# A change to a kernel

A Trainium2 kernel in Tile. Each change is traced through the code before it is run; then its result is given, and at the end why.

## The inputs

From the reference program:

~~~python
D_MODEL = 1024
BATCH = 1
SEQ = 256
DEPTH = 1
HEAD_DIM = 64
N_MOBA_HEADS = 8
N_FOX_HEADS = 8
MOBA_WIDTH = N_MOBA_HEADS * HEAD_DIM
FOX_WIDTH = N_FOX_HEADS * HEAD_DIM
MOBA_BLOCK = 256
MOBA_TOPK = 3
Q_CHUNK = 128
ROPE_THETA = 500000.0
ROPE_DIM = HEAD_DIM // 4
D_FF = 11 * D_MODEL // 4
CONV_WIDTH = 3
NORM_EPS = 1e-6
N_BRANCH = 2
NEG_INF = -1e30
IN_SPLITS = (MOBA_WIDTH, MOBA_WIDTH, MOBA_WIDTH, FOX_WIDTH, FOX_WIDTH, FOX_WIDTH, N_FOX_HEADS, N_BRANCH * D_MODEL)
IN_COLS = sum(IN_SPLITS)
kernel_name = "hybrid_moba_fox_gated_convffn"
_drawn_inputs = setup_inputs
def setup_inputs(seed: int = 0) -> dict:
    key = jax.random.key(seed)
    ks = jax.random.split(key, 18)
    f32 = jnp.float32
    def nrm(k, shape, scale):
        return jax.random.normal(k, shape, f32) * scale
    def gain(k, shape):
        return 1.0 + 0.02 * jax.random.normal(k, shape, f32)
    return {
        "x": nrm(ks[0], (BATCH, SEQ, D_MODEL), 1.0),
        "attn_norm_g": gain(ks[1], (DEPTH, D_MODEL)),
        "w_in": nrm(ks[2], (DEPTH, D_MODEL, IN_COLS), D_MODEL ** -0.5),
        "b_forget": nrm(ks[3], (DEPTH, N_FOX_HEADS), 0.1),
        "b_gate": nrm(ks[4], (DEPTH, N_BRANCH, D_MODEL), 0.1),
        "moba_q_norm_g": gain(ks[5], (DEPTH, HEAD_DIM)),
        "moba_k_norm_g": gain(ks[6], (DEPTH, HEAD_DIM)),
        "fox_q_norm_g": gain(ks[7], (DEPTH, HEAD_DIM)),
        "fox_k_norm_g": gain(ks[8], (DEPTH, HEAD_DIM)),
        "w_branch_moba": nrm(ks[9], (DEPTH, MOBA_WIDTH, D_MODEL), MOBA_WIDTH ** -0.5),
        "w_branch_fox": nrm(ks[10], (DEPTH, FOX_WIDTH, D_MODEL), FOX_WIDTH ** -0.5),
        "w_out": nrm(ks[11], (DEPTH, D_MODEL, D_MODEL), D_MODEL ** -0.5),
        "ffn_norm_g": gain(ks[12], (DEPTH, D_MODEL)),
        "w_ffn_up": nrm(ks[13], (DEPTH, D_MODEL, 2 * D_FF), D_MODEL ** -0.5),
        "ffn_conv_w": nrm(ks[14], (DEPTH, CONV_WIDTH, D_FF), CONV_WIDTH ** -0.5),
        "ffn_conv_b": nrm(ks[15], (DEPTH, D_FF), 0.02),
        "w_ffn_down": nrm(ks[16], (DEPTH, D_FF, D_MODEL), D_FF ** -0.5),
    }
def setup_inputs(seed=0):
    import zlib
    import numpy as np
    out = dict(_drawn_inputs(seed))
    spreads = {}
    factors = {'attn_norm_g': 4.832,
     'b_forget': 3.153,
     'b_gate': 3.687,
     'moba_q_norm_g': 8.0,
     'moba_k_norm_g': 8.0,
     'fox_q_norm_g': 8.0,
     'fox_k_norm_g': 8.0,
     'ffn_norm_g': 4.056,
     'ffn_conv_b': 5.646}
    for name, (base, spread) in spreads.items():
        noise = np.random.default_rng([zlib.crc32(name.encode()), seed]).standard_normal(out[name].shape)
        drawn = base * np.exp(spread * noise) if base else spread * noise
        out[name] = __import__('jax').numpy.asarray(drawn.astype(out[name].dtype))
    for name, factor in factors.items():
        out[name] = (out[name] * factor).astype(out[name].dtype)
    return out
~~~

## The kernel

This version passes the check below.

~~~python
from contextlib import ExitStack
import numpy as np
import concourse.bass as bass
import concourse.tile as tile
from concourse import mybir
from concourse._compat import with_exitstack
F32 = mybir.dt.float32
F32R = mybir.dt.float32r
BF16 = mybir.dt.bfloat16
AF = mybir.ActivationFunctionType
ALU = mybir.AluOpType
AX = mybir.AxisListType
PSUM = bass.MemoryType.PSUM
DRAM = bass.MemoryType.DRAM
P = 128
S = 256
NT = 2
D = 1024
KT = D // P
HD = 64
NH = 8
W4 = 512
DFF = 2816
NF = DFF // P
EPS = 1e-6
BIG = 1e30
HALF = 8
RB, HB, AHEAD = 3, 6, 5
NWARM = 9
SOON = 45
GAPS = (160, 96)
QUARTERS = ((0, 1), (3, 2))
HX = S + 8
HEADW = HX + 2 * W4
C_G2, C_BG, C_CW, C_CB, C_QG, C_BF, C_GR = 0, 8, 24, 90, 112, 116, 124
C_END = 156
@with_exitstack
def decoder_block(ctx, tc, a, out):
    nc = tc.nc
    sb = ctx.enter_context(tc.tile_pool(name="sb", bufs=1))
    ps = ctx.enter_context(tc.tile_pool(name="ps", bufs=1, space=PSUM))
    dr = ctx.enter_context(tc.tile_pool(name="dr", bufs=1, space=DRAM))
    ctx.enter_context(tc.manual_schedule(engines={mybir.EngineType.PE}))
    def T(shape, tag, bufs=1, dt=F32):
        return sb.tile(shape, dt, tag=tag, bufs=bufs, name=tag)
    def flip(a):
        return a.rearrange("p (h c) -> p h c", h=2)[:, ::-1]
    def bank():
        return ps.tile([P, 512], F32, tag="bank", bufs=8, name="bank")
    def gap(tag, n):
        nc.gpsimd.memset(T([P, n // 4], tag), 0.0)
    def T16(n, tag, dt=F32R):
        t = T([P, n * S + 64], tag, 1, dt)
        return t[:, 4:4 + n * S].rearrange("p (k t) -> p k t", k=n)
    gap("gap0", GAPS[0])
    for tag in ("whi", "wlo"):
        T([P, 1088], tag, HB, F32R)
    gap("gap1", GAPS[1])
    for tag in ("xh", "xl", "oh", "ol"):
        T16(KT, tag)
    for tag in ("qT", "kT", "aT"):
        T16(4, tag)
    nc.scalar.preload_act_table_set("natural_log_exp_and_others")
    chunks = [("qkv", m, h) for m in range(4) for h in range(2)]
    chunks += [("wg", c) for c in range(KT)]
    chunks += [("wb", c) for c in range(4)]
    chunks += [("wo", c) for c in range(4)]
    for j in range(NF // 2):
        chunks += [("wu", 2 * j), ("wu", 2 * j + 1)]
        if j > 0:
            chunks.append(("wd", j - 1))
    chunks.append(("wd", NF // 2 - 1))
    units = [(("head", k), 0) for k in range(KT)] + [(c, h) for c in chunks for h in range(2)]
    pos = {u: i for i, u in enumerate(units)}
    split = {}
    loads = {}
    rs_done = []
    state = {"next": 0, "raw": None}
    def after(i, j):
        tc.add_manual_dep(i.ins, j.ins.name, mybir.DependencyInfo(mybir.DependencyClass.NoSync, mybir.DependencyReason.DATA), reason="order")
    def load(upto):
        while state["next"] <= min(upto, len(units) - 1):
            c, h = units[state["next"]]
            if c[0] == "head":
                k = c[1]
                if k < 2:
                    raw = gates[:, 4 * k:4 * k + 4].rearrange("p a b t -> p (a b t)")
                    for s0, s1 in ((0, HX + W4), (HX + W4, HEADW)):
                        loads[c] = nc.sync.dma_start(raw[:, s0:s1], a["head"][k][:, s0:s1])
                    x, g, raw = raw[:, 0:S], raw[:, S:S + 1], raw[:, HX:HEADW]
                    nc.gpsimd.tensor_copy(xT[:, k], x)
                else:
                    if k % 2 == 0:
                        state["raw"] = T([P, 2048], "raw", RB)
                    raw = state["raw"][:, k % 2 * 1024:(k % 2 + 1) * 1024]
                    x, g = xT[:, k], g1[:, k:k + 1]
                    nc.sync.dma_start(x, a["head"][k][:, 0:S])
                    loads[c] = nc.sync.dma_start(raw, a["head"][k][:, HX:HEADW])
                xlo = split_x(k, x, g)
                at, n = 44, 2 if k < 2 else 1
            else:
                at, n = 44 if c[0] == "qkv" else 0, 1
                if h == 0:
                    src = a[c[0]]
                    for j in c[1:]:
                        src = src[j]
                    state["raw"] = T([P, 2048], "raw", RB)
                    loads[c] = nc.sync.dma_start(state["raw"], src)
                raw = state["raw"][:, h * 1024:(h + 1) * 1024]
            hi = T([P, 1088], "whi", HB, F32R)[:, at:at + 1024]
            lo = T([P, 1088], "wlo", HB, F32R)[:, at:at + 1024]
            w = 1024 // n
            for j in range(n):
                s = slice(j * w, (j + 1) * w)
                i = nc.scalar.activation(hi[:, s], raw[:, s], AF.Copy)
                d = nc.vector.tensor_tensor(lo[:, s], raw[:, s], hi[:, s].bitcast(F32), op=ALU.subtract)
                if (c, h) == (("qkv", 0, 1), 0):
                    after(i, rs_done[0])
                    after(d, rs_done[1])
                if c[0] == "head" and j == 0:
                    after(d, xlo)
            if c[0] == "head":
                square_x(k, x, i)
            split[c, h] = (hi, lo)
            state["next"] += 1
    def use(c, h):
        load(min(pos[c, h] + AHEAD, KT + 1) if c[0] == "head" else pos[c, h] + AHEAD)
        return split.pop((c, h))
    gates = T([P, KT, 2, S], "gates")
    sm = T([P, C_END], "sm")
    g1 = T([P, KT], "g1")
    nc.scalar.dma_start(g1, a["g1"])
    def col(c, n=1):
        return sm[:, c:c + n]
    xT = T([P, KT, S], "xT")
    xh = T16(KT, "xh")
    xl = T16(KT, "xl")
    xss = T([P, 2, S], "xss")
    xsq = []
    def split_x(k, x, g):
        if k < 2:
            nc.vector.tensor_scalar_mul(xh[:, k], x, g)
        else:
            nc.scalar.activation(xh[:, k], x, AF.Copy, scale=g)
        return nc.vector.scalar_tensor_tensor(xl[:, k], x, g, xh[:, k].bitcast(F32), op0=ALU.mult, op1=ALU.subtract)
    def square_x(k, x, i):
        sq = T([P, 512], "sq", 2)[:, 0:S]
        after(nc.scalar.activation(sq, x, AF.Square), i)
        if k == 1:
            nc.gpsimd.tensor_tensor(xss[:, 1], xsq[0], sq, op=ALU.add)
        elif k > 1:
            nc.gpsimd.tensor_tensor(xss[:, k % 2], xss[:, (k + 1) % 2], sq, op=ALU.add)
        xsq.append(sq)
    warm = nc.const_aps.tensor(1.0, (P, 512), BF16)
    wp = bank()
    for j in range(NWARM):
        nc.tensor.matmul(wp, warm[:, 0:P], warm, start=True, stop=True)
    load(5)
    ones1 = T([P, 1], "ones1")
    nc.vector.memset(ones1, 1.0)
    cst = T([P, 840], "cst")
    ident = cst[:, 0:128]
    ones = cst[:, 256:384]
    mask3 = cst[:, 384:768]
    cos2 = cst[:, 768:832].rearrange("p (t c) -> p t c", t=NT)
    sel = cst[:, 832:840]
    wfr = T([P, KT, NH], "wfr")
    wfg = T([P, KT, 32], "wfg")
    nc.gpsimd.memset(wfg, 0.0)
    gq = T([P, 2], "gq")
    def tables():
        for t, n in ((sm, "smalls"), (cst, "consts"), (wfr, "wf")):
            after(nc.sync.dma_start(t, a[n]), loads["head", KT - 1])
        nc.gpsimd.memset(sel_wide.bitcast(F32), 0.0)
        nc.gpsimd.tensor_copy(sel_wide[:, 0:NH], sel)
        nc.vector.tensor_scalar_mul(gq, sm[:, C_QG:C_QG + 4:2], -HD ** -0.5)
        nc.vector.tensor_tensor(wfg[:, :, 0:NH], wfr, g1[:, :, None].to_broadcast([P, KT, NH]), op=ALU.mult)
    def rsqrt_mean(dst, ss, n, shape, tag, bufs=2):
        w = T([P, 3] + shape, tag, bufs)
        v, y, t = w[:, 0], w[:, 1], w[:, 2]
        nc.vector.tensor_scalar(v, ss, 1.0 / n, EPS, op0=ALU.mult, op1=ALU.add)
        i = nc.scalar.activation(t, v, AF.Ln), nc.scalar.activation(y, t, AF.Exp, scale=-0.5)
        nc.vector.scalar_tensor_tensor(t, v, -0.5, y, op0=ALU.mult, op1=ALU.mult)
        nc.vector.tensor_tensor(t, t, y, op=ALU.mult)
        d = nc.vector.scalar_tensor_tensor(dst, t, 1.5, y, op0=ALU.add, op1=ALU.mult)
        return i + (d,)
    rsw = T([P, 32], "rsw")
    nc.gpsimd.memset(rsw, 0.0)
    rs = rsw[:, 0:NT]
    rsB = T([P, S], "rsB")
    rope = []
    flat = T16(4, "aT")
    sel_wide = flat[:, 2, 0:P]
    def norm1():
        ssp = bank()
        for t in range(NT):
            nc.tensor.matmul(ssp[:, t:t + 1], xss[:, 1, t * P:(t + 1) * P], ones1, start=True, stop=True)
        rs_done.extend(rsqrt_mean(rs, ssp[:, 0:NT], D, [NT], "rsv")[1:])
        rsT = T([P, 32], "rsT")
        nc.vector.transpose(rsT, rsw)
        rd = dr.tile([NT, P], F32, name="rd")
        for t in range(NT):
            nc.gpsimd.dma_start(rd[t].rearrange("(i p) -> i p", p=32), rsT[t:P:32])
        nc.gpsimd.dma_start(rsB, bass.AP(tensor=rd.tensor, offset=rd.offset, ap=[[0, P], [1, S]]))
        for i in range(2):
            gr = sm[:, C_GR + 16 * i:C_GR + 16 * (i + 1)][:, None, :].to_broadcast([P, NT, 16])
            rc = T([P, NT, 16], f"rc{i}")
            rsn = T([P, NT, 16], f"rsn{i}")
            nc.vector.tensor_tensor(rc, cos2[:, :, 0:16], gr, op=ALU.mult)
            nc.vector.tensor_tensor(rsn, cos2[:, :, 16:32], gr, op=ALU.mult)
            rope.append((rc, rsn))
    V = T([P, NT, 2 * W4], "V")
    def project_qk(k, pts):
        wh, wl = use(("head", k), 0)
        for m, pt in enumerate(pts):
            rh, rl = wh[:, m * W4:(m + 1) * W4], wl[:, m * W4:(m + 1) * W4]
            for i, (lhs, rhs) in enumerate(((xh, rh), (xl, rh), (xh, rl))):
                for t in range(NT):
                    nc.tensor.matmul(pt[t], lhs[:, k, t * P:(t + 1) * P], rhs, start=(k == 0 and i == 0), stop=(k == KT - 1 and i == 2))
    def project(m, pt, h, between=None):
        for hh in range(2):
            if hh and between:
                between()
            wh, wl = use(("qkv", m - 2, h), hh)
            turns = [(k2, i, t) for k2 in range(2) for i in range(3) for t in range(NT)]
            if h == 0 and hh == 0:
                turns.sort(key=lambda x: x[2])
            for k2, i, t in turns:
                k = 4 * h + 2 * hh + k2
                c = slice(k2 * 512, (k2 + 1) * 512)
                lhs, rhs = ((xh, wh), (xl, wh), (xh, wl))[i]
                nc.tensor.matmul(pt[t], lhs[:, k, t * P:(t + 1) * P], rhs[:, c], start=(k == 0 and i == 0), stop=(k == KT - 1 and i == 2))
    def finish_v(pt, m):
        c = slice(m * W4, (m + 1) * W4)
        nc.scalar.activation(V[:, 0, c], pt[0], AF.Copy, scale=rs[:, 0:1])
        for r, q in (halves, halves[::-1]):
            nc.scalar.activation(V[r, 1, c], pt[1][q], AF.Copy, scale=rs[q, 1:2])
    def finish_qk(br, pts):
        n = len(pts)
        ss = T([P, 2, NT, NH], "ss", 2)[:, 0:n]
        for m, (isk, pt) in enumerate(pts):
            for t in range(NT):
                sq = T([P, W4], "sq", 2)
                nc.scalar.activation(sq, pt[t], AF.Square, scale=rs[:, t:t + 1])
                nc.vector.tensor_reduce(ss[:, m, t], sq.rearrange("p (h d) -> p h d", h=NH), axis=AX.X, op=ALU.add)
        f = T([P, 2, NT, NH], "qf", 2)[:, 0:n]
        rsqrt_mean(f.rearrange("p m t h -> p (m t h)"), ss.rearrange("p m t h -> p (m t h)"), HD, [n * NT * NH], "qfv")
        nc.vector.tensor_tensor(f, f, rs[:, None, :, None].to_broadcast([P, n, NT, NH]), op=ALU.mult)
        qns = []
        for m, (isk, pt) in enumerate(pts):
            qn = T([P, NT, NH, HD], "qn", 2)
            qns.append(qn)
            for t in range(NT):
                nc.vector.tensor_tensor(qn[:, t], pt[t].rearrange("p (h d) -> p h d", h=NH),
                                        f[:, m, t, :, None].to_broadcast([P, NH, HD]), op=ALU.mult)
            if br == 0:
                rc, rsn = rope[isk]
                p1 = T([P, NT, NH, 16], "p1", 1)
                p2 = T([P, NT, NH, 16], "p2", 1)
                x16 = qn[:, :, :, 0:16]
                nc.vector.tensor_tensor(p1, x16, rc[:, :, None, :].to_broadcast([P, NT, NH, 16]), op=ALU.mult)
                nc.vector.tensor_tensor(p2, x16, rsn[:, :, None, :].to_broadcast([P, NT, NH, 16]), op=ALU.mult)
                nc.vector.tensor_tensor(qn[:, :, :, 0:8], p1[:, :, :, 0:8], p2[:, :, :, 8:16], op=ALU.add)
                nc.vector.tensor_tensor(qn[:, :, :, 8:16], p1[:, :, :, 8:16], p2[:, :, :, 0:8], op=ALU.add)
        return qns
    qT = T16(4, "qT", F32)
    kT = T16(4, "kT", F32)
    halves = (slice(0, HD), slice(HD, P))
    def turn_qk(qn, br, isk):
        g = col(C_QG + 2 * br + 1) if isk else gq[:, br:br + 1]
        tp = banks()
        for t in range(NT):
            for b in range(4):
                for h, r in enumerate(halves):
                    src = qn[r, t, 2 * b:2 * b + 2].rearrange("p h d -> p (h d)")
                    nc.tensor.transpose(tp[h][:, (4 * t + b) * HD:(4 * t + b + 1) * HD], src, ident[r, r])
        dst = (kT if isk else qT).rearrange("p b (m c) -> p m b c", m=4)
        places = (slice(2, 0, -1), slice(3, None, -3)) if isk else (slice(0, 4, 2), slice(1, 4, 2))
        for h in range(2):
            src = tp[h].rearrange("p (t b c) -> p t b c", t=NT, b=4)
            nc.scalar.activation(dst[:, places[h]], src, AF.Copy, scale=g)
    bias = T([P, NH, 384], "bias")
    cc = T([P, NT, NH], "cc")
    cW = T([32, S], "cW")
    nc.gpsimd.memset(cW, 0.0)
    cT = cW[0:NH]
    cU = T([32, S], "cU")
    fg = {}
    def forget_a():
        fp = bank()
        for k in range(KT):
            r = slice(32 * (k % 4), 32 * (k % 4 + 1))
            nc.tensor.matmul(fp[r, :S], wfg[:, k], xT[:, k], start=(k < 4), stop=(k >= 4))
        nc.scalar.activation(flat[:, 0], fp[:, :S], AF.Copy)
        nc.vector.tensor_tensor(flat[:, 1], fp[:, :S], flat[:, 0].bitcast(F32), op=ALU.subtract)
    def row(i):
        return gates[:NH, i // 2, i % 2]
    def forget_b():
        ft = bank()[:, 0:S]
        for i in range(2):
            nc.tensor.matmul(ft, sel_wide, flat[:, i], start=(i == 0), stop=(i == 1))
        nc.vector.tensor_tensor(row(1), ft[:NH], rsB[:NH], op=ALU.mult)
    def forget_chain(done):
        bf = col(C_BF)[:NH]
        z, az, e, u, l, d, r = (row(i) for i in range(1, 8))
        nc.scalar.activation(az, z, AF.Abs, bias=bf)
        nc.scalar.activation(e, az, AF.Exp, scale=-1.0)
        nc.vector.tensor_scalar_add(u, e, 1.0)
        nc.scalar.activation(l, u, AF.Ln)
        nc.scalar.activation(r, l, AF.Exp, scale=-1.0)
        nc.vector.scalar_tensor_tensor(d, u, -1.0, e, op0=ALU.add, op1=ALU.subtract)
        nc.gpsimd.tensor_tensor(d, d, r, op=ALU.mult)
        nc.gpsimd.tensor_tensor(l, l, d, op=ALU.subtract)
        nc.vector.tensor_scalar(z, z, bf, 0.0, op0=ALU.add, op1=ALU.min)
        nc.gpsimd.tensor_tensor(z, z, l, op=ALU.subtract)
        scan = nc.vector.tensor_tensor_scan(cT, nc.const_aps.tensor(1.0, (NH, S), F32), z, 0.0, ALU.mult, ALU.add)
        after(scan, done)
        cd = dr.tile([NH, S], F32, name="cd")
        nc.gpsimd.dma_start(cd, cT)
        cB = gates[:, 4:].rearrange("p a b t -> p (a b) t")
        nc.gpsimd.dma_start(cB, bass.AP(tensor=cd.tensor, offset=cd.offset, ap=[[0, P], [S, NH], [1, S]]))
        fg.update(cB=cB)
        nc.vector.transpose(cU, cW)
        turned = cU.rearrange("p (i h) -> p i h", h=32)
        for i in range(4):
            step = 6 if i < 2 else 2
            nc.gpsimd.tensor_copy(cc[32 * i:32 * (i + 1)], turned[:, i:i + step + 1:step, 0:NH])
    def forget_bias(done):
        for j, (kb, t) in enumerate([(0, 0), (1, 1), (0, 1)]):
            dst = bias[:, :, j * P:(j + 1) * P]
            src = fg["cB"][:, :, kb * P:(kb + 1) * P]
            if kb:
                d4, src = (v.rearrange("p n (h c) -> p n h c", h=2) for v in (dst, src))
                i = nc.vector.tensor_tensor(d4, src[:, :, ::-1], cc[:, t, :, None, None].to_broadcast([P, NH, 2, HD]), op=ALU.subtract)
                after(i, done)
            else:
                i = nc.vector.tensor_tensor(dst, src, cc[:, t, :, None].to_broadcast([P, NH, P]), op=ALU.subtract)
                after(i, done)
            if j != 2:
                nc.vector.tensor_tensor(dst, dst, mask3[:, None, j * P:(j + 1) * P].to_broadcast([P, NH, P]), op=ALU.add)
    oh = T16(KT, "oh")
    ol = T16(KT, "ol")
    probs = {}
    last_exp = []
    def scores(br):
        sps = [banks() for _ in range(3)]
        at = [((0, 0), (0, P)), ((0, 3 * P), (1, 0)), ((2, 0), (1, S)), ((2, P), (2, S))]
        def piece(n, t, j):
            b, o = at[n][t]
            return sps[b][j][:, o:o + (t + 1) * P]
        for n, pair in enumerate(range(4)):
            for t in range(NT):
                for c, q in enumerate(QUARTERS[t]):
                    seen, unseen = (slice(0, (q + 1) * HD), slice((q + 1) * HD, P)) if t == 0 else (slice((3 - q) * HD, S), slice(0, (3 - q) * HD))
                    keys = slice(seen.start + (1 - t) * P, seen.stop + (1 - t) * P)
                    for j, r in enumerate(halves):
                        nc.tensor.matmul(piece(n, t, j)[halves[c], seen], qT[r, pair, q * HD:(q + 1) * HD], kT[r, pair, keys], start=True, stop=True)
                    if q % 2 == 0:
                        for j, r in enumerate(halves):
                            nc.tensor.matmul(piece(n, t, j)[halves[c], unseen], warm[r, 0:HD], warm[r, 0:HD], start=True, stop=True)
        return [[[piece(n, t, j) for t in range(NT)] for j in range(2)] for n in range(4)]
    def softmax(br, pair, sps):
        s = T([P, 2, 384], "s", 4)
        nm = T([P, 2, 2], "nm", 4)
        l = T([P, 2, 2], "l", 4)
        for j in range(2):
            h = 2 * pair + j
            sp = sps[j]
            for i, c in enumerate((slice(0, 128), slice(128, 384))):
                nc.vector.tensor_tensor_reduce(s[:, j, c], sp[i], mask3[:, c] if br == 0 else bias[:, h, c],
                                               scale=1.0, scalar=3e38, op0=ALU.add, op1=ALU.min, accum_out=nm[:, j, i:i + 1])
            for i, c in enumerate((slice(0, 128), slice(128, 384))):
                last_exp[:] = [nc.scalar.activation(s[:, j, c], s[:, j, c], AF.Exp, scale=-1.0, bias=nm[:, j, i:i + 1], accum_out=l[:, j, i:i + 1])]
        r = T([P, 2, 2], "r", 4)
        nc.vector.reciprocal(r, l)
        for j in range(2):
            for i, c in enumerate((slice(0, 128), slice(128, 384))):
                n = nc.vector.tensor_scalar_mul(s[:, j, c], s[:, j, c], r[:, j, i:i + 1])
        probs[br, pair] = s
        return n
    def turn(br):
        pT = T([P, 4, 2, 384], "pT")
        tps = [banks() for _ in range(3)]
        for g in range(24):
            pair, j, b = g // 6, g // 3 % 2, g % 3
            s = probs[br, pair]
            for h, r in enumerate(halves):
                nc.tensor.transpose(tps[g // 8][h][:, g % 8 * HD:(g % 8 + 1) * HD], s[r, j, b * P:(b + 1) * P], ident[r, r])
        dst = pT.rearrange("p q j (b h c) -> p h (q j b) c", b=3, h=2)
        for i in range(3):
            for h in range(2):
                nc.scalar.activation(dst[:, h, 8 * i:8 * i + 8], tps[i][h].rearrange("p (g c) -> p g c", g=8), AF.Copy)
        for pair in range(4):
            probs[br, pair] = pT[:, pair]
    def values(br):
        ops = banks()
        o4 = [o.rearrange("p (h b t) -> p h b t", h=2, b=4) for o in ops]
        def product(o, r, k, b, c, pair, j, start, stop):
            vc = br * W4 + (2 * pair + j) * HD
            p = probs[br, pair][:, j, b * P:(b + 1) * P]
            p = flip(p) if b else p.rearrange("p (h c) -> p h c", h=2)
            nc.tensor.matmul(o, V[r, k, vc:vc + HD], p[r, c], start=start, stop=stop)
        one, two, both, full = slice(0, 1), slice(1, 2), slice(0, 2), slice(0, P)
        for i, k, b, c in ((0, 0, 0, two), (1, 0, 2, both), (1, 1, 1, two)):
            for pair in range(4):
                for j, m in enumerate(halves):
                    product(o4[i][m, c, pair], full, k, b, c, pair, j, b != 1 and pair == 0, False)
        for pair in range(4):
            for j, m in enumerate(halves):
                product(o4[0][m, 0, pair], halves[0], 0, 0, one, pair, j, False, pair == 3)
                product(o4[1][m, 0, pair], halves[1], 1, 1, one, pair, j, False, pair == 3)
        b = slice(4 * br, 4 * br + 4)
        for i in range(2):
            h, l = (v[:, b, i * P:(i + 1) * P].rearrange("p b (h t) -> p h b t", h=2) for v in (oh, ol))
            nc.scalar.activation(h, o4[i], AF.Copy)
            nc.vector.tensor_tensor(l, o4[i], h.bitcast(F32), op=ALU.subtract)
    def twin(kind, c, dst, mh, ml, late=False, between=None):
        for h in range(2):
            wh, wl = use((kind, c), h)
            turns = [(i, k4) for k4 in range(4) for i in range(2)] if late and h else [(i, k4) for i in range(2) for k4 in range(4)]
            for i, k4 in turns:
                o = dst[:, i * S:(i + 1) * S]
                k = 4 * h + k4
                w = slice(k4 * 256 + i * P, k4 * 256 + (i + 1) * P)
                nc.tensor.matmul(o, wh[:, w], mh[:, k], start=(k == 0 and i == 0), stop=False)
                nc.tensor.matmul(o, wh[:, w], ml[:, k], start=False, stop=False)
                nc.tensor.matmul(o, wl[:, w], mh[:, k], start=False, stop=(k == KT - 1 and i == 1))
                if h and between and (i, k4) == turns[0]:
                    between()
    def gate(c):
        gp = bank()
        twin("wg", c, gp, xh, xl)
        nc.vector.tensor_tensor(gates[:, c], gp.rearrange("p (b t) -> p b t", b=2), rsB[:, None, :].to_broadcast([P, 2, S]), op=ALU.mult)
    def gate_sigmoid(c):
        for br in range(2):
            i = nc.scalar.activation(gates[:, c, br], gates[:, c, br], AF.Sigmoid, bias=col(C_BG + br * KT + c))
            after(i, last_exp[0])
        return i
    def soon():
        return tc.high_priority(offset=SOON)
    def banks():
        return [bank() for _ in range(NT)]
    pq, pk, pv = banks(), banks(), banks()
    for k in range(KT):
        project_qk(k, (pq, pk))
        if k == 2:
            tables()
    with soon():
        norm1()
        qn, kn = finish_qk(0, ((0, pq), (1, pk)))
    project(2, pv, 0)
    project(2, pv, 1)
    finish_v(pv, 0)
    pq, pk = banks(), banks()
    project(3, pq, 0)
    project(3, pq, 1)
    with soon():
        forget_a()
    turn_qk(qn, 0, 0)
    turn_qk(kn, 0, 1)
    with soon():
        qn, = finish_qk(1, ((0, pq),))
    def between():
        with soon():
            forget_b()
    project(4, pk, 0, between)
    with soon():
        sps = scores(0)
        for pair in range(2):
            done = softmax(0, pair, sps[pair])
    forget_chain(done)
    project(4, pk, 1)
    with soon():
        kn, = finish_qk(1, ((1, pk),))
    for pair in range(2, 4):
        done = softmax(0, pair, sps[pair])
    pv = banks()
    project(5, pv, 0)
    project(5, pv, 1)
    finish_v(pv, 1)
    gate(0)
    with soon():
        forget_bias(done)
    turn(0)
    gate(1)
    values(0)
    turn_qk(qn, 1, 0)
    turn_qk(kn, 1, 1)
    gate(2)
    with soon():
        for pair, sp in enumerate(scores(1)):
            softmax(1, pair, sp)
    gate(3)
    gate(4)
    gate(5)
    gate(6)
    turn(1)
    gate(7)
    values(1)
    sig = [gate_sigmoid(c) for c in range(KT)]
    tables = [nc.scalar.preload_act_table_set("natural_log_exp_and_others")]
    for i in sig:
        after(tables[0], i)
    mh = T16(KT, "xh")
    ml = T16(KT, "xl")
    for c in range(4):
        bp = banks()
        for br in range(2):
            wh, wl = use(("wb", c), br)
            for j in range(2):
                o = bp[j][:, br * S:(br + 1) * S]
                for k in range(4):
                    w = slice(k * 256 + j * P, k * 256 + (j + 1) * P)
                    nc.tensor.matmul(o, wh[:, w], oh[:, 4 * br + k], start=(k == 0), stop=False)
                    nc.tensor.matmul(o, wh[:, w], ol[:, 4 * br + k], start=False, stop=False)
                    nc.tensor.matmul(o, wl[:, w], oh[:, 4 * br + k], start=False, stop=(k == 3))
        for j in range(2):
            b = 2 * c + j
            m2 = T([P, 2, S], "sq", 2)
            nc.vector.tensor_tensor(m2, bp[j].rearrange("p (b t) -> p b t", b=2), gates[:, b], op=ALU.mult)
            nc.vector.tensor_tensor(m2[:, 0], m2[:, 0], m2[:, 1], op=ALU.add)
            nc.scalar.activation(mh[:, b], m2[:, 0], AF.Copy)
            nc.vector.tensor_tensor(ml[:, b], m2[:, 0], mh[:, b].bitcast(F32), op=ALU.subtract)
    hh = T16(KT, "oh")
    hl = T16(KT, "ol")
    acc = [bank() for _ in range(4)]
    x1 = xT
    sqs = T([P, S], "sqs")
    for c in range(4):
        for h in range(2):
            wh, wl = use(("wo", c), h)
            j = 2 * (c % 2) + h
            for i in range(2):
                o = acc[j][:, i * S:(i + 1) * S]
                for k4 in range(4):
                    k = 4 * (c // 2) + k4
                    w = slice(k4 * 256 + i * P, k4 * 256 + (i + 1) * P)
                    nc.tensor.matmul(o, wh[:, w], mh[:, k], start=(k == 0 and i == 0), stop=False)
                    nc.tensor.matmul(o, wh[:, w], ml[:, k], start=False, stop=False)
                    nc.tensor.matmul(o, wl[:, w], mh[:, k], start=False, stop=(k == KT - 1 and i == 1))
            if c >= 2:
                xx = x1[:, 2 * j:2 * j + 2]
                nc.vector.tensor_tensor(xx, acc[j].rearrange("p (b t) -> p b t", b=2), xx, op=ALU.add)
                for b in (2 * j, 2 * j + 1):
                    g = col(C_G2 + b)
                    nc.scalar.activation(hh[:, b], x1[:, b], AF.Copy, scale=g)
                    nc.vector.scalar_tensor_tensor(hl[:, b], x1[:, b], g, hh[:, b].bitcast(F32), op0=ALU.mult, op1=ALU.subtract)
                sq = T([P, 2, S], "sq", 2)
                nc.scalar.activation(sq, xx, AF.Square)
                if j == 0:
                    nc.gpsimd.tensor_tensor(sqs, sq[:, 0], sq[:, 1], op=ALU.add)
                else:
                    nc.gpsimd.tensor_tensor(sqs, sqs, sq[:, 0], op=ALU.add)
                    nc.gpsimd.tensor_tensor(sqs, sqs, sq[:, 1], op=ALU.add)
    sqr = T([P, NH, 384], "bias", 1, F32R)
    sqh, sql, ones_r = sqr[:, 0, 0:S], sqr[:, 1, 0:S], sqr[:, 2, 0:P]
    nc.gpsimd.tensor_copy(ones_r, ones)
    nc.scalar.activation(sqh, sqs, AF.Copy)
    nc.gpsimd.tensor_tensor(sql, sqs, sqh.bitcast(F32), op=ALU.subtract)
    sp = bank()
    rs2 = T([P, S], "rs2")
    acts = {}
    def up(f):
        up_ = bank()
        twin("wu", f, up_, hh, hl, f == 0, norm2 if f == 1 else None)
        return up_
    def norm2():
        nc.tensor.matmul(sp[:, 0:S], ones_r, sqh, start=True, stop=False)
        nc.tensor.matmul(sp[:, 0:S], ones_r, sql, start=False, stop=True)
        i = rsqrt_mean(rs2, sp[:, 0:S], D, [S], "s", 4)
        after(i[0], tables[0])
        tables.append(nc.scalar.preload_act_table_set("silu_and_others"))
        after(tables[1], i[1])
    def finish_up(f, up_):
        ev = T([P, 2, S], "sq", 2)
        nc.vector.tensor_tensor(ev, up_.rearrange("p (b t) -> p b t", b=2), rs2[:, None, :].to_broadcast([P, 2, S]), op=ALU.mult)
        u, g = ev[:, 0], ev[:, 1]
        w = T([P, 3, S], "s", 4)
        cv, sl, av = w[:, 0], w[:, 1], w[:, 2]
        nc.scalar.activation(cv, g, AF.Identity, scale=col(C_CW + 2 * NF + f), bias=col(C_CB + f))
        nc.vector.scalar_tensor_tensor(cv[:, 1:], g[:, 0:S - 1], col(C_CW + NF + f), cv[:, 1:], op0=ALU.mult, op1=ALU.add)
        nc.vector.scalar_tensor_tensor(cv[:, 2:], g[:, 0:S - 2], col(C_CW + f), cv[:, 2:], op0=ALU.mult, op1=ALU.add)
        i = nc.scalar.activation(sl, cv, AF.Silu)
        if f < 2:
            after(i, tables[1])
        nc.vector.tensor_tensor(av, u, sl, op=ALU.mult)
        if f % 2 == 0:
            acts[f // 2] = T16(4, ("qT", "kT", "aT")[f // 2 % 3])
        ah, al = acts[f // 2][:, f % 2], acts[f // 2][:, 2 + f % 2]
        nc.scalar.activation(ah, av, AF.Copy)
        nc.vector.tensor_tensor(al, av, ah.bitcast(F32), op=ALU.subtract)
    acc = [bank() for _ in range(5)]
    yy = T([P, KT, S], "gates")
    def down(p):
        ac = acts.pop(p)
        last = p == NF // 2 - 1
        w2 = [use(("wd", p), h) for h in range(2)]
        order = [(h, d) for d in ((0, 1), (2, 3), (4, 5), (6,), (7,)) for h in range(2)] if last else [(h, (d,)) for h in range(2) for d in range(KT)]
        for h, ds in order:
            wh, wl = w2[h]
            ah, al = ac[:, h], ac[:, 2 + h]
            for d in ds:
                b = 4 if d == 7 else d // 2
                c = d % 2 if d < 6 else 0
                o = acc[b][:, c * S:(c + 1) * S]
                w = slice(d * P, (d + 1) * P)
                nc.tensor.matmul(o, wh[:, w], ah, start=(p == 0 and h == 0 and c == 0), stop=False)
                nc.tensor.matmul(o, wh[:, w], al, start=False, stop=False)
                nc.tensor.matmul(o, wl[:, w], ah, start=False, stop=(last and h == 1 and d == ds[-1]))
            if last and h == 1:
                n = len(ds)
                y = yy[:, ds[0]:ds[0] + n]
                nc.vector.tensor_tensor(y, acc[b][:, 0:n * S].rearrange("p (b t) -> p b t", b=n), x1[:, ds[0]:ds[0] + n], op=ALU.add)
                nc.sync.dma_start(out[:, ds[0]:ds[0] + n], y)
    for j in range(NF // 2):
        u = up(2 * j)
        if j > 0:
            finish_up(2 * j, u)
        v = up(2 * j + 1)
        if j == 0:
            finish_up(0, u)
        finish_up(2 * j + 1, v)
        if j > 0:
            down(j - 1)
    down(NF // 2 - 1)
def _layout(i):
    f = np.float32
    x = i["x"][0]
    w = i["w_in"][0]
    k128 = lambda m: m.reshape(-1, P, m.shape[1]).transpose(1, 0, 2)
    c = np.ascontiguousarray
    a = {}
    qkv = w[:, :6 * W4].reshape(2, 4, P, 6, W4)
    a["qkv"] = c(qkv[:, :, :, 2:].transpose(3, 0, 2, 1, 4).reshape(4, 2, P, 2048))
    a["head"] = c(np.concatenate([x.T.reshape(KT, P, S), np.tile(i["attn_norm_g"][0].reshape(KT, P, 1), (1, 1, 8)), qkv[:, :, :, 0:2].reshape(KT, P, 2 * W4)], 2))
    a["wf"] = c(k128(w[:, 6 * W4:6 * W4 + NH]))
    wg = w[:, 6 * W4 + NH:].reshape(KT, P, 2, KT, P)
    a["wg"] = c(wg.transpose(3, 1, 0, 2, 4).reshape(KT, P, 2048))
    wb = np.concatenate([i["w_branch_moba"][0], i["w_branch_fox"][0]]).reshape(KT, P, 4, 256)
    a["wb"] = c(wb.transpose(2, 1, 0, 3).reshape(4, P, 2048))
    wo = i["w_out"][0].reshape(2, 4, P, 2, 2, 256)
    a["wo"] = c(wo.transpose(0, 3, 2, 4, 1, 5).reshape(4, P, 2048))
    wu = i["w_ffn_up"][0].reshape(KT, P, 2, NF, P)
    a["wu"] = c(wu.transpose(3, 1, 0, 2, 4).reshape(NF, P, 2048))
    a["wd"] = c(i["w_ffn_down"][0].reshape(NF // 2, 2, P, D).transpose(0, 2, 1, 3).reshape(NF // 2, P, 2048))
    sm = np.empty((P, C_END), f)
    a["g1"] = c(i["attn_norm_g"][0].reshape(KT, P).T)
    sm[:, C_G2:C_G2 + 8] = i["ffn_norm_g"][0].reshape(KT, P).T
    sm[:, C_BG:C_BG + 16] = i["b_gate"][0].reshape(2 * KT, P).T
    sm[:, C_CW:C_CW + 66] = i["ffn_conv_w"][0].reshape(3 * NF, P).T
    sm[:, C_CB:C_CB + 22] = i["ffn_conv_b"][0].reshape(NF, P).T
    gm = ["moba_q_norm_g", "moba_k_norm_g", "fox_q_norm_g", "fox_k_norm_g"]
    for j, n in enumerate(gm):
        sm[0:64, C_QG + j] = sm[64:128, C_QG + j] = i[n][0]
        if j < 2:
            sm[0:16, C_QG + j] = sm[64:80, C_QG + j] = 1.0
            sm[:, C_GR + 16 * j:C_GR + 16 * (j + 1)] = i[n][0][None, 0:16]
    sm[:, C_BF:C_BF + 8] = 0.0
    sm[0:8, C_BF] = i["b_forget"][0]
    a["smalls"] = sm
    cs = np.zeros((P, 840), f)
    cs[:, 0:128] = np.eye(P)
    tri = np.tril(np.ones((P, P), f))
    cs[:, 128:256] = tri.T
    cs[:, 256:384] = 1.0
    mask = np.where(tri > 0, f(0), f(BIG))
    cs[:, 384:512] = mask
    cs[:, 512:640] = np.roll(mask, (64, 64), (0, 1))
    inv = np.power(f(500000.0), -np.arange(HALF, dtype=f) * f(2.0) / f(16)).astype(f)
    ang = np.arange(S, dtype=f)[:, None] * inv[None]
    co, si = np.cos(ang), np.sin(ang)
    tab = np.concatenate([co, co, si, -si], 1).reshape(NT, P, 32).transpose(1, 0, 2)
    cs[:, 768:832] = tab.reshape(P, 64)
    cs[np.arange(P) % 32 < NH, 832 + np.arange(P)[np.arange(P) % 32 < NH] % 32] = 1.0
    a["consts"] = cs
    return a
def kernel(**inputs):
    import concourse.bacc as bacc
    from concourse.bass_utils import run_bass_kernel_spmd
    inputs = {k: np.asarray(v) for k, v in inputs.items()}
    arrays = _layout(inputs)
    nc = bacc.Bacc("TRN2", target_bir_lowering=False, num_devices=1, dynamic_dma_scratch_size=4096)
    args = {n: nc.dram_tensor("in_" + n, v.shape, mybir.dt.from_np(v.dtype), kind="ExternalInput").ap() for n, v in arrays.items()}
    out = nc.dram_tensor("out_0", (P, KT, S), F32, kind="ExternalOutput").ap()
    with tile.TileContext(nc) as tc:
        decoder_block(tc, args, out)
    r = run_bass_kernel_spmd(nc, [{"in_" + n: v for n, v in arrays.items()}], core_ids=[0])
    return np.ascontiguousarray(r.results[0]["out_0"].transpose(2, 1, 0)).reshape(1, S, D)
~~~

## The check

Each version is built for the chip and then run in the instruction-level simulator with its race detector on. The run must end, and the outputs must be finite and agree with the reference within bounds. A version can fail by a data race, a semaphore race, a deadlock, NaN or inf, wrong values, a read of memory that it has not written, or a refusal by the build. The simulator fills memory that was never written with NaN and refuses most reads of bytes that still belong to an earlier tile. Tile gives a tile its slot at its first write; tiles of one tag take their slots in the order in which the code first writes them, while other ready work may be reordered; a deadlock over slots is found when the kernel is built.

## Change 1, to the kernel above

~~~diff
--- before.py
+++ after.py
@@ -351,13 +351,15 @@
         for n, pair in enumerate(range(4)):
             for t in range(NT):
                 for c, q in enumerate(QUARTERS[t]):
-                    seen, unseen = (slice(0, (q + 1) * HD), slice((q + 1) * HD, P)) if t == 0 else (slice((3 - q) * HD, S), slice(0, (3 - q) * HD))
+                    seen = slice(0, (q + 1) * HD) if t == 0 else slice((3 - q) * HD, S)
                     keys = slice(seen.start + (1 - t) * P, seen.stop + (1 - t) * P)
                     for j, r in enumerate(halves):
                         nc.tensor.matmul(piece(n, t, j)[halves[c], seen], qT[r, pair, q * HD:(q + 1) * HD], kT[r, pair, keys], start=True, stop=True)
-                    if q % 2 == 0:
-                        for j, r in enumerate(halves):
-                            nc.tensor.matmul(piece(n, t, j)[halves[c], unseen], warm[r, 0:HD], warm[r, 0:HD], start=True, stop=True)
+        for b, c, o in ((0, 0, slice(64, 512, 384)), (0, 1, slice(128, 129, 1)), (1, 1, slice(0, 512, 256)), (2, 0, slice(64, 256, 128)), (2, 1, slice(256, 257, 1))):
+            for j in range(2):
+                starts = range(o.start, o.stop, o.step)
+                u = sps[b][j][halves[c]].rearrange("p (g c) -> p g c", c=HD)[:, o.start // HD:starts[-1] // HD + 1:max(1, o.step // HD)]
+                nc.vector.memset(u, 0.0)
         return [[[piece(n, t, j) for t in range(NT)] for j in range(2)] for n in range(4)]
     def softmax(br, pair, sps):
         s = T([P, 2, 384], "s", 4)
~~~

### Trace

1. The diff has one function, `scores`, in two places.
   - (a) `unseen` is dropped and `seen` keeps its formula. It indexes columns of `piece(n, t, j)` in the six tiles `sps[b][j]`, tag "bank".
   - (b) The `if q % 2 == 0` matmuls of `warm` into unseen columns go. After the loops, ten `nc.vector.memset(u, 0.0)` write strided 64-column groups of the same six PSUM tiles, on `halves[c]`. No new tag, tile or manual dependency appears.

2. `seen`. For t=0 it gives 0:64 (q=0) and 0:128 (q=1); for t=1 it gives 0:256 (q=3) and 64:256 (q=2). Before the change the values were the same. `keys` still depends on `seen` and `t` only, and `unseen` has no other reader.

3. Which bytes lose their writer? `QUARTERS = ((0, 1), (3, 2))` makes q=0 land at t=0, c=0, columns 64:128, and q=2 at t=1, c=1, columns 0:64. With `at`:
   - lower half: bank 0 at 64 (n=0) and 384+64=448 (n=1); bank 2 at 64 (n=2) and 128+64=192 (n=3);
   - upper half: bank 0 at 128 (n=0); bank 1 at 0 (n=1) and 256 (n=2); bank 2 at 256 (n=3).
   That is eight groups per j.

4. Which bytes do the memsets write? Each bank row is viewed as 8 groups of 64.
   - (0,0,64:512:384): starts 64, 448; slice [1:8:6] gives groups 1, 7, columns 64 and 448.
   - (0,1,128:129:1): [2:3:1], group 2, column 128; `max(1, 0)` keeps the step at 1.
   - (1,1,0:512:256): starts 0, 256; [0:5:4] gives 0, 4, columns 0 and 256.
   - (2,0,64:256:128): starts 64, 192; [1:4:2] gives 1, 3, columns 64 and 192.
   - (2,1,256:257:1): [4:5:1], column 256.
   Eight groups, each matching step 3, in the right half, and none overlaps a seen column. Coverage is exact.

5. Does 0 instead of 64 change a value? The old product was a sum of 64 ones. In `softmax` the column gets `mask3` or `bias` added. Block 0 of the mask holds BIG for rows 0:64, columns 64:128. Block 1 is `np.roll(mask, (64, 64), (0, 1))`; rows 64:128, columns 0:64 come from original rows 0:64, columns 64:128, BIG again. `forget_bias` adds the same mask for j=0 and j=1. In fp32 64+1e30 and 0+1e30 are both 1e30, and the exponential is 0. The value is indifferent.

6. Can a later `start=True` damage the zeros? The Trainium skill's PSUM page says `first_mm` clears the bits of a bank by quadrant and leaves data alone; VectorE writes do not touch the bits. The zeros also come after every score matmul in code order. The next tile in each bank opens with a start, so leftover zeros are not accumulated onto: in `twin`, the i=1 half finds its bits cleared by the i=0 start.

7. Does DVE meet PE in one bank? The memset columns are disjoint from the matmul columns, yet the PSUM page names any same bank and quadrant access by two engines as a collision. Tile's bank tracker orders same-bank pairs of engines within a tensor, so the memset waits for the bank's earlier matmuls. Softmax's `tensor_tensor_reduce` reads the zeroed columns on the same engine with a tracked dependency. Ordered.

8. Is the operand legal? VectorE may write PSUM in 4-byte dtypes; the tile is F32. Partition starts are 0 and 64 and the partition comes from dim 0. `sps[b][j][halves[c]]` has the form of `pt[1][q]`, and the rearrange splits 512 into 8 by 64. It builds.

9. Slots and cycles. First writes of the six tiles remain matmuls at n=0 t0, n=1 t1 and n=2 t0, so the "bank" order is as before: six tiles plus `pk` make eight. The memsets depend on score matmuls; those depend on `turn_qk` copies and on banks freed by earlier `finish_v`, `finish_qk`, `forget_a` and `forget_b`, none of which depends on these memsets. Softmax pair 0 waits for matmuls in bank 0 only, and PE needs no softmax result between them. No cycle forms; the same holds in `scores(1)`, where the gate banks precede.

10. Forecast: the riskiest access is the DVE write into banks that PE has just filled, closed by the same-bank ordering and by placement after the last score matmul. Coverage matches group for group, and the mask absorbs the value. A pass is expected.

Verdict before the run: it passes the check (chance of passing: 91 in 100).

### Result

The version passed the check. It also gave the right result on a Trainium2 chip.

## Why change 1 passed

A near version read memory that it had not written, or went out of bounds:

~~~text
RuntimeError: Attempt to read data for psum tensor bank_664 (id: 19) accessed memory that's potentially conflicting with
  - bank_568 (line 49, id: 15)
~~~

From that version to this one:

~~~diff
--- before.py
+++ after.py
@@ -352,8 +352,13 @@
             for t in range(NT):
                 for c, q in enumerate(QUARTERS[t]):
-                    seen, unseen = (slice(0, (q + 1) * HD), slice((q + 1) * HD, P)) if t == 0 else (slice((3 - q) * HD, S), slice(0, (3 - q) * HD))
+                    seen = slice(0, (q + 1) * HD) if t == 0 else slice((3 - q) * HD, S)
                     keys = slice(seen.start + (1 - t) * P, seen.stop + (1 - t) * P)
                     for j, r in enumerate(halves):
                         nc.tensor.matmul(piece(n, t, j)[halves[c], seen], qT[r, pair, q * HD:(q + 1) * HD], kT[r, pair, keys], start=True, stop=True)
+        for b, c, o in ((0, 0, slice(64, 512, 384)), (0, 1, slice(128, 129, 1)), (1, 1, slice(0, 512, 256)), (2, 0, slice(64, 256, 128)), (2, 1, slice(256, 257, 1))):
+            for j in range(2):
+                starts = range(o.start, o.stop, o.step)
+                u = sps[b][j][halves[c]].rearrange("p (g c) -> p g c", c=HD)[:, o.start // HD:starts[-1] // HD + 1:max(1, o.step // HD)]
+                nc.vector.memset(u, 0.0)
         return [[[piece(n, t, j) for t in range(NT)] for j in range(2)] for n in range(4)]
     def softmax(br, pair, sps):
~~~

The weak point is the set of columns that no score matmul writes: 64:128 for q=0 and 0:64 for q=2. `softmax` still reads whole pieces through `sp[i]`, so a new tile needs those columns written first. The near version computes `unseen` but has nothing that writes it; in its diff the `return` follows the score matmul directly. Its message names a read of bank_664 whose bytes may still belong to bank_568. The reader is likely the `tensor_tensor_reduce` in `softmax`; the message names tiles, not the instruction.

The new loop supplies the writer. Its starts are 64 and 448, 128, 0 and 256, 64 and 192, and 256, with `halves[c]` choosing the rows. That makes eight groups per j, matching the eight groups that `at` and `QUARTERS` leave open. The zero is harmless because `mask3`, or `bias` with the mask added, puts 1e30 there and the exponential gives 0.

The deciding rule comes from the check and the message: for most reads, the `tensor_tensor_reduce` in `softmax` included, every byte read must have been written under the current tile. In the kernel before change 1, the `warm` matmuls under `if q % 2 == 0` did that. The PSUM page adds that `first_mm` clears bits, not data, and that VectorE writes leave the bits alone, so neither the zeros nor the scores are lost.

The trace in hindsight. Steps 3 and 4 decided it: the eight open groups and the eight memset groups per j agree on recount, and ten memsets per call is right. Step 5 recounts too, with 64 rows of ones giving 64, absorbed by 1e30. The result settles step 8's question over the strided operand, step 7's ordering of VectorE against TensorE in one bank, and step 9's slot question, in the build and the simulator; the chip run separately gave the right result. Step 7 rested on Tile's same-bank tracking and step 8 partly on the likeness to `pt[1][q]`; neither used left-out lines.

To carry over. When the fill of masked score columns moves to another instruction, list each unwritten column group by tile and partition half and match it to the new writes, because the masked read still touches those bytes.
